# A change to a kernel

A Trainium2 kernel in Tile for eight cores. Each change is traced through the code before it is run; then its result is given, and at the end why.

## The inputs

From the reference program:

~~~python
D_MODEL = 1024
BATCH = 1
SEQ = 1024
DEPTH = 1
SB_HEADS = 16
SB_HEAD_DIM = 64
SB_WIDTH = SB_HEADS * SB_HEAD_DIM
SB_BLOCK = 128
GLA_HEADS = 4
GLA_KEY_WIDTH = D_MODEL // 2
GLA_VALUE_WIDTH = D_MODEL
GLA_DK = GLA_KEY_WIDTH // GLA_HEADS
GLA_DV = GLA_VALUE_WIDTH // GLA_HEADS
GLA_GATE_RANK = 16
GLA_GATE_TAU = 16.0
GLA_CHUNK = 64
D_FF = -(-8 * D_MODEL // (3 * 256)) * 256
RMS_EPS = 1e-6
IN_SIZES = (SB_WIDTH, SB_WIDTH, SB_WIDTH,
            GLA_KEY_WIDTH, GLA_KEY_WIDTH, GLA_VALUE_WIDTH, GLA_VALUE_WIDTH, GLA_GATE_RANK,
            D_MODEL, D_MODEL)
IN_WIDTH = sum(IN_SIZES)
kernel_name = "hybrid_stickbreak_gla_gated_block"
_drawn_inputs = setup_float32
def setup_float32(seed: int = 0) -> dict:
    key = jax.random.key(0)
    ks = jax.random.split(key, 16)
    f32 = jnp.float32
    nrm = lambda k, shape, fan_in: jax.random.normal(k, shape, f32) * (fan_in ** -0.5)
    gain = lambda k, shape: 1.0 + 0.02 * jax.random.normal(k, shape, f32)
    return {
        "x": jax.random.normal(ks[0], (BATCH, SEQ, D_MODEL), f32),
        "norm1_g": gain(ks[1], (DEPTH, D_MODEL)),
        "w_in": nrm(ks[2], (DEPTH, D_MODEL, IN_WIDTH), D_MODEL),
        "sb_q_norm_g": gain(ks[3], (DEPTH, SB_HEAD_DIM)),
        "sb_k_norm_g": gain(ks[4], (DEPTH, SB_HEAD_DIM)),
        "gla_gate_w2": nrm(ks[5], (DEPTH, GLA_GATE_RANK, GLA_KEY_WIDTH), GLA_GATE_RANK),
        "gla_gate_b": 0.1 * jax.random.normal(ks[6], (DEPTH, GLA_KEY_WIDTH), f32),
        "gla_out_norm_g": gain(ks[7], (DEPTH, GLA_DV)),
        "w_branch_sb": nrm(ks[8], (DEPTH, SB_WIDTH, D_MODEL), SB_WIDTH),
        "w_branch_gla": nrm(ks[9], (DEPTH, GLA_VALUE_WIDTH, D_MODEL), GLA_VALUE_WIDTH),
        "w_out": nrm(ks[10], (DEPTH, D_MODEL, D_MODEL), D_MODEL),
        "norm2_g": gain(ks[11], (DEPTH, D_MODEL)),
        "w_ffn_gate": nrm(ks[12], (DEPTH, D_MODEL, D_FF), D_MODEL),
        "w_ffn_up": nrm(ks[13], (DEPTH, D_MODEL, D_FF), D_MODEL),
        "w_ffn_down": nrm(ks[14], (DEPTH, D_FF, D_MODEL), D_FF),
    }
def setup_float32(seed=0):
    import zlib
    import numpy as np
    out = dict(_drawn_inputs(seed))
    spreads = {}
    factors = {'norm1_g': 3.243,
     'sb_q_norm_g': 22.578,
     'sb_k_norm_g': 29.11,
     'gla_gate_b': 3.792,
     'gla_out_norm_g': 8.0,
     'norm2_g': 11.349}
    for name, (base, spread) in spreads.items():
        noise = np.random.default_rng([zlib.crc32(name.encode()), seed]).standard_normal(out[name].shape)
        drawn = base * np.exp(spread * noise) if base else spread * noise
        out[name] = __import__('jax').numpy.asarray(drawn.astype(out[name].dtype))
    for name, factor in factors.items():
        out[name] = (out[name] * factor).astype(out[name].dtype)
    return out
def setup_inputs():
    return {k: jnp.asarray(v).astype(jnp.bfloat16) for k, v in setup_float32(0).items()}
~~~

## The kernel

This version passes the check below.

~~~python
from contextlib import ExitStack
import concourse.bass as bass
from concourse import mybir
F32 = mybir.dt.float32
BF = mybir.dt.bfloat16
FP = mybir.dt.float16
AF = mybir.ActivationFunctionType
ALU = mybir.AluOpType
AX = mybir.AxisListType
GROUPS = [list(range(8))]
EPS = 1e-6
SB0 = 14336
OT = SB0 + 4 * 4096 + 3 * 2080 + 4 * 2048
HT = OT + 2048
CW = HT + 16384
SL = [CW + 18688 + 16384 * j for j in range(3)]
XS = SL[2] + 16384
ON_ACT = ()
def input_shard_spec():
    four = ("core_a", "core_b")
    return {"gla_gate_w2": (None, None, four), "gla_gate_b": (None, four)}
def kernel(tc, ins, outs):
    nc = tc.nc
    out = outs[0]
    x = ins["x"][0]
    w_in = ins["w_in"][0].rearrange("(ko p) n -> p ko n", p=128)
    w_bsb = ins["w_branch_sb"][0].rearrange("(ko p) n -> p ko n", p=128)
    w_bgla = ins["w_branch_gla"][0].rearrange("(ko p) n -> p ko n", p=128)
    w_out = ins["w_out"][0].rearrange("(ko p) n -> p ko n", p=128)
    w_gate = ins["w_ffn_gate"][0].rearrange("(ko p) n -> p ko n", p=128)
    w_up = ins["w_ffn_up"][0].rearrange("(ko p) n -> p ko n", p=128)
    w_down = ins["w_ffn_down"][0].rearrange("(ko p) n -> p ko n", p=128)
    es = ExitStack()
    with es:
        pers = es.enter_context(tc.sbuf_pool(name="pers", bufs=1))
        big = es.enter_context(tc.sbuf_pool(name="big", bufs=1))
        KB = 1024
        ps = es.enter_context(tc.psum_pool(name="ps", bufs=1))
        idle = [0]
        def fill(t, lhsT, rhs=None):
            n, idle[0] = idle[0], 0
            for _ in range(n):
                if rhs is None:
                    tr(t[:, 0, :], lhsT[:], lhsT[:])
                else:
                    mm(t[:, 0:128], lhsT=lhsT[:], rhs=rhs[:], start=True, stop=True)
            return t
        def mm_ps():
            return fill(ps.tile([128, 512], F32, name="mm", tag="mm", bufs=3), bones, bones)
        def z_ps():
            return fill(ps.tile([128, 512], F32, name="z", tag="z", bufs=2), bones, bones)
        def tr_ps(dt):
            return fill(ps.tile([128, 8, 128], dt, name="tr", tag="tr", bufs=2), ident_f if dt == FP else ident_b)
        def o_ps():
            return fill(ps.tile([128, 512], F32, name="ops", tag="ops", bufs=1), bones, bones)
        ph1 = ExitStack()
        p1 = ph1.enter_context(tc.sbuf_pool(name="p1", bufs=1))
        def after(inst, prev):
            tc.add_manual_dep(inst.ins, prev.ins.name,
                              mybir.DependencyInfo(mybir.DependencyClass.NoSync, mybir.DependencyReason.DATA),
                              reason="act tables")
        last = {}
        def pinned(key, inst):
            if key in last:
                after(inst, last[key])
            last[key] = inst
            return inst
        def mm(*a, **k):
            return pinned("pe", nc.tensor.matmul(*a, **k))
        def tr(*a):
            return pinned("pe", nc.tensor.transpose(*a))
        def act(**k):
            return pinned("act", nc.scalar.activation(**k))
        def dve(what, **k):
            return pinned("dve", getattr(nc.vector, what)(**k))
        def pool(what, **k):
            return pinned("pool", getattr(nc.gpsimd, what)(**k))
        pid_s = nc.sync.partition_id()
        pid_g = nc.gpsimd.partition_id()
        ident_f = pers.tile([128, 128], FP, name="ident_f")
        ident_b = pers.tile([128, 128], BF, name="ident_b")
        ident_w = pers.tile([128, 128], F32, name="ident_w")
        ones = pers.tile([128, 128], F32, name="ones")
        nc.vector.memset(ones[:], 1.0)
        for idt in (ident_f, ident_b, ident_w):
            nc.gpsimd.affine_select(out=idt[:], in_=ones[:], pattern=[[-1, 128]], compare_op=ALU.is_equal,
                                    fill=0.0, base=0, channel_multiplier=1)
        nhalf = pers.tile([128, 16], F32, name="nhalf")
        nc.vector.memset(nhalf[:], -0.5)
        epst = pers.tile([128, 1], F32, name="epst")
        nc.vector.memset(epst[:], EPS)
        onesb = pers.tile([128, 1], BF, name="onesb")
        nc.vector.memset(onesb[:], 1.0)
        bones = pers.tile([128, 128], BF, name="bones")
        nc.vector.memset(bones[:], 0.0)
        for h in range(2):
            nc.vector.memset(bones[64 * h:64 * h + 64, 64 * h:64 * h + 64], 1.0)
        dmask = pers.tile([128, 32], F32, name="dmask")
        for b in range(4):
            nc.gpsimd.affine_select(out=dmask[32 * b:32 * b + 32, :], in_=ones[32 * b:32 * b + 32, 0:32],
                                    pattern=[[1, 32]], compare_op=ALU.is_ge, fill=0.0, base=0,
                                    channel_multiplier=-1)
        idle[0] = 36
        z_ps()
        xts = []
        def load_x(b):
            xt = big.tile([128, 1024], BF, name="xt%d" % b, offset=(0 if b < 4 else SL[2]) + 2 * (b % 4) * KB)
            nc.sync.dma_start(out=xt[:], in_=x[b * 128:(b + 1) * 128, :])
            xts.append(xt)
        w_row = big.tile([128, 8, 400], BF, name="w_row", offset=CW)
        w_t = [big.tile([128, 8, 128], BF, name="w_t%d" % j, offset=CW + 6400 + 2048 * j if j < 4 else 2048 * j) for j in range(6)]
        def col(dst, off):
            nc.sync.dma_start(out=dst, in_=w_in[:, :, bass.ds(off, 128)])
        load_x(0)
        g1 = pers.tile([128, 8], BF, name="g1")
        nc.scalar.dma_start(out=g1[:], in_=ins["norm1_g"][0].rearrange("(ko p) -> p ko", p=128))
        hd = pid_s // 2
        w_sk, w_sq, w_gk, w_gq, w_gs, w_gg = w_t
        load_x(1)
        col(w_row[:, :, 0:128], pid_s * 128 + 4096)
        nc.sync.dma_start(out=w_row[:, :, 128:144], in_=w_in[:, :, 6144:6160])
        load_x(2)
        load_x(3)
        col(w_row[:, :, 144:272], pid_s * 128 + 5120)
        load_x(4)
        col(w_row[:, :, 272:400], pid_s * 128 + 2048)
        for b in range(5, 8):
            load_x(b)
        col(w_sk[:], pid_s * 128 + 1024)
        col(w_sq[:], pid_s * 128)
        w2 = pers.tile([16, 128], BF, name="w2")
        nc.sync.dma_start(out=w2[:], in_=ins["gla_gate_w2"][0])
        gb = pers.tile([128, 1], BF, name="gb")
        nc.sync.dma_start(out=gb[:], in_=ins["gla_gate_b"][0].rearrange("(p o) -> p o", o=1))
        gqk = pers.tile([128, 2], BF, name="gqk")
        for j, nm in enumerate(("sb_q_norm_g", "sb_k_norm_g")):
            for h in range(2):
                nc.sync.dma_start(out=gqk[64 * h:64 * h + 64, j:j + 1],
                                    in_=ins[nm][0].rearrange("(p o) -> p o", o=1))
        gout = pers.tile([128, 128], BF, name="gout")
        half = pid_s % 2
        nc.sync.dma_start(out=gout[:], in_=ins["gla_out_norm_g"][0][bass.ds(half * 128, 128)].unsqueeze(0)
                            .to_broadcast([128, 128]))
        rmask = p1.tile([128, 4, 128], BF, name="rmask")
        nc.gpsimd.memset(rmask[:], 1.0)
        nc.gpsimd.memset(rmask[:, :, 0:1], 0.0)
        S = [p1.tile([128, 4, 128], BF, name="S%d" % hf) for hf in range(2)]
        for t in S:
            nc.gpsimd.memset(t[:], 0.0)
        ngb = pers.tile([128, 1], F32, name="ngb")
        gsc = pers.tile([128, 1], F32, name="gsc")
        g2 = pers.tile([128, 8], BF, name="g2")
        xo = pers.tile([128, 1024], BF, name="xo")
        col(w_gk[:], hd * 128 + 3584)
        col(w_gq[:], hd * 128 + 3072)
        nc.sync.dma_start(out=g2[:], in_=ins["norm2_g"][0].rearrange("(ko p) -> p ko", p=128))
        nc.sync.dma_start(out=xo[:], in_=x[bass.ds(pid_s * 128, 128), :])
        def rsqrt_mean(dst, ssum, n, w):
            nc.vector.tensor_scalar(out=dst, in0=ssum, scalar1=1.0 / n, scalar2=EPS, op0=ALU.mult, op1=ALU.add)
            nc.gpsimd.tensor_tensor(out=dst, in0=dst, in1=nhalf[:, 0:w], op=ALU.pow)
        hT = [big.tile([128, 8, 512], FP, name="hT%d" % hf, offset=HT + 8192 * hf) for hf in range(2)]
        osend = p1.tile([128, 8, 130], BF, name="osend")
        gsend = p1.tile([128, 8, 256], BF, name="gsend")
        og = pers.tile([128, 8, 130], BF, name="og")
        gall = pers.tile([128, 8, 256], BF, name="gall")
        oall = pers.tile([128, 8, 128], FP, name="oall")
        ss8 = pers.tile([128, 8], F32, name="ss8")
        oT = big.tile([128, 8, 128], FP, name="oT", offset=OT)
        cs = [big.tile([128, 4, 128], F32, name="cs%d" % hf, offset=XS + 12288 + 2048 * hf) for hf in range(2)]
        sqT = [p1.tile([128, 4, 128], FP, name="sqT%d" % hf) for hf in range(2)]
        skT = [p1.tile([128, 4, 128], FP, name="skT%d" % hf) for hf in range(2)]
        rks = [[p1.tile([128, 4, 2], F32, name="r%d%d" % (hf, j)) for j in range(2)] for hf in range(2)]
        dec = [p1.tile([128, 4, 1], F32, name="dec%d" % hf) for hf in range(2)]
        E = [{nm: p1.tile([128, 4, 128], BF, name="%s%d" % (nm, hf)) for nm in ("k128", "k64", "kD", "qD", "qi", "kl")}
             for hf in range(2)]
        sq4 = pers.tile([128, 4], F32, name="sq4")
        rg = pers.tile([128, 4], F32, name="rg")
        D = {}
        st = {}
        state = [None]
        count = {}
        steps = {}
        def step(*names):
            def reg(fn):
                for nm in names:
                    steps[nm[0]] = (fn, nm[1:])
                return fn
            return reg
        def slot(key, n):
            count[key] = count.get(key, -1) + 1
            return count[key] % n
        flat = lambda t: t[:].rearrange("p a b -> p (a b)")
        def blkview(t, blk):
            return flat(t).rearrange("p (n l) -> p n l", l=blk)
        def dtile():
            return big.tile([128, 4, 128], F32, name="d", offset=XS + 2048 * slot("d", 4))
        def mean(dst, ssum, n):
            dve("tensor_scalar", out=dst, in0=ssum, scalar1=1.0 / n, scalar2=EPS, op0=ALU.mult, op1=ALU.add)
        def rsqrt(dst, w):
            pool("tensor_tensor", out=dst, in0=dst, in1=nhalf[:, 0:w], op=ALU.pow)
        def t_proj(w, hf):
            pp = mm_ps()
            for ko in range(8):
                mm(pp[:], lhsT=w[:, ko, :], rhs=hT[hf][:, ko, :], start=ko == 0, stop=ko == 7)
            return pp
        blocks = range(8)
        halves = range(2)
        pairs = [(f, j) for f in range(2) for j in range(2)]
        @step(*[("sq%d" % b, b) for b in blocks])
        def _(b):
            junk = big.tile([128, 1024], BF, name="junk", offset=12 * KB)
            D["ss", b] = p1.tile([128, 1], F32, name="ss", tag="ss", bufs=8)
            act(out=junk[:], in_=xts[b][:], func=AF.Square, accum_out=D["ss", b][:])
        @step(*[("rs%d" % b, b) for b in blocks])
        def _(b):
            D["rs", b] = p1.tile([128, 1], F32, name="rs", tag="rs", bufs=8)
            mean(D["rs", b][:], D["ss", b][:], 1024)
        @step(*[("pw%d" % b, b) for b in blocks])
        def _(b):
            rsqrt(D["rs", b][:], 1)
        @step(*[("xn%d" % b, b) for b in blocks])
        def _(b):
            D["xn", b] = big.tile([128, 1024], FP, name="xn", offset=(8 + 2 * slot("xn", 2)) * KB)
            dve("tensor_scalar", out=D["xn", b][:], in0=xts[b][:], scalar1=D["rs", b][:], scalar2=None, op0=ALU.mult)
        @step(*[("T%d" % b, b) for b in blocks])
        def _(b):
            tp = D["T", b] = tr_ps(FP)
            for ko in range(8):
                tr(tp[:, ko, :], D["xn", b][:, ko * 128:(ko + 1) * 128], ident_f[:])
            D["nT"] = D.get("nT", 0) + 1
            if D["nT"] == 8:
                col(w_gg[:], pid_s * 128 + 7184)
                col(w_gs[:], pid_s * 128 + 6160)
        @step(*[("ht%d" % b, b) for b in blocks])
        def _(b):
            if b in ON_ACT:
                if b == ON_ACT[0]:
                    D["g1f"] = pers.tile([128, 8], F32, name="g1f")
                    dve("tensor_copy", out=D["g1f"][:], in_=g1[:])
                for ko in range(8):
                    act(out=hT[b // 4][:, ko, b % 4 * 128:b % 4 * 128 + 128], in_=D["T", b][:, ko, :], func=AF.Copy,
                        scale=D["g1f"][:, ko:ko + 1])
                return
            dve("tensor_tensor", out=hT[b // 4][:, :, b % 4 * 128:b % 4 * 128 + 128], in0=D["T", b][:],
                in1=g1[:].unsqueeze(2).to_broadcast([128, 8, 128]), op=ALU.mult)
        @step(*[("A%d" % b, b, 0) for b in blocks], *[("R%d" % b, b, 1) for b in blocks])
        def _(b, j):
            pp = D["rows", b, j] = mm_ps()
            c0, c1 = ((0, 144), (144, 400))[j]
            for ko in range(8):
                mm(pp[:, 0:c1 - c0], lhsT=hT[b // 4][:, ko, b % 4 * 128:b % 4 * 128 + 128], rhs=w_row[:, ko, c0:c1],
                   start=ko == 0, stop=ko == 7)
        @step(*[("ga%d" % b, b) for b in blocks])
        def _(b):
            D["gv", b] = p1.tile([128, 144], BF, name="gvlr", tag="gvlr", bufs=8)
            act(out=D["gv", b][:], in_=D["rows", b, 0][:, 0:144], func=AF.Copy)
        @step(*[("gb%d" % b, b) for b in blocks])
        def _(b):
            D["rv", b] = p1.tile([128, 256], FP, name="rsv", tag="rsv", bufs=8)
            act(out=D["rv", b][:], in_=D["rows", b, 1][:, 0:256], func=AF.Copy)
        @step(*[("lr%d" % f, f) for f in halves])
        def _(f):
            tp = D["lr", f] = tr_ps(BF)
            for b in range(4):
                tr(tp[0:16, b, :], D["gv", 4 * f + b][:, 128:144], ident_b[:])
        @step(*[("lre%d" % f, f) for f in halves])
        def _(f):
            D["lrT", f] = p1.tile([16, 4, 128], BF, name="lrT", tag="lrT", bufs=1)
            act(out=D["lrT", f][:], in_=D["lr", f][0:16, 0:4, :], func=AF.Copy)
        @step(*[("cum%d" % f, f) for f in halves])
        def _(f):
            D["cum", f] = mm_ps()
            mm(D["cum", f][:], lhsT=w2[:], rhs=D["lrT", f][:], start=True, stop=True)
        @step(*[("sp%d" % f, f) for f in halves])
        def _(f):
            if f == D.setdefault("first sp", f):
                dve("tensor_scalar", out=ngb[:], in0=gb[:], scalar1=-1.0, scalar2=None, op0=ALU.mult)
            D["sp", f] = dtile()
            act(out=flat(D["sp", f]), in_=D["cum", f][:], func=AF.Softplus, scale=-1.0, bias=ngb[:])
        @step(*[("cs%d" % f, f) for f in halves])
        def _(f):
            dve("tensor_tensor_scan", out=flat(cs[f]), data0=flat(rmask), data1=flat(D["sp", f]), initial=0.0,
                op0=ALU.mult, op1=ALU.add)
        @step(*[("d%s%d" % (c, f), c, f) for c in "ABCD" for f in halves])
        def _(c, f):
            blk, pos = {"A": (128, 63), "B": (64, 31), "C": (32, 15), "D": (128, 127)}[c]
            d = D["d", c, f] = dtile()
            v = blkview(cs[f], blk)
            (pool if c == "A" else dve)("tensor_tensor", out=blkview(d, blk), in0=v,
                                        in1=v[:, :, pos:pos + 1].to_broadcast([128, 512 // blk, blk]),
                                        op=ALU.subtract)
            if c == "C":
                dve("tensor_scalar", out=flat(d), in0=flat(d), scalar1=1280.0, scalar2=-1280.0, op0=ALU.min,
                    op1=ALU.max)
        def expo(out_, in_, sc):
            act(out=out_, in_=in_, func=AF.Exp, scale=sc)
        @step(*[("e%s%d" % (c, f), c, f) for c in "ABCDq" for f in halves])
        def _(c, f):
            e = E[f]
            if c == "q":
                expo(e["qi"][:], cs[f][:], -1.0 / 16)
                expo(dec[f][:], cs[f][:, :, 127:128], -1.0 / 16)
                return
            d = D["d", c, f]
            if c == "C":
                expo(e["kD"][:], d[:], 1.0 / 16)
                expo(e["qD"][:], d[:], -1.0 / 16)
            elif c == "D":
                expo(e["kl"][:], d[:], 1.0 / 16)
            else:
                blk = 128 if c == "A" else 64
                h = blk // 2
                ev, dv = blkview(e["k%d" % blk], blk), blkview(d, blk)
                expo(ev[:, :, 0:h], dv[:, :, 0:h], 1.0 / 16)
                expo(ev[:, :, h:blk], dv[:, :, h:blk], -1.0 / 16)
        @step(*[("SP%d%d" % p, *p) for p in pairs])
        def _(f, j):
            D["SP", f, j] = t_proj((w_sk, w_sq)[j], f)
        @step(*[("sk%d%d" % p, *p) for p in pairs])
        def _(f, j):
            D["sq", f, j] = p1.tile([128, 512], BF, name="sqk", tag="sqk", bufs=2)
            act(out=D["sq", f, j][:], in_=D["SP", f, j][:], func=AF.Square)
        @step(*[("ev%d%d" % p, *p) for p in pairs])
        def _(f, j):
            if j == 1:
                dve("tensor_copy", out=flat(sqT[f]), in_=D["SP", f, j][:])
                return
            if f == D.setdefault("first ev", f):
                dve("tensor_tensor", out=gsc[:], in0=gqk[:, 0:1], in1=gqk[:, 1:2], op=ALU.mult)
                dve("tensor_scalar", out=gsc[:], in0=gsc[:], scalar1=0.125, scalar2=None, op0=ALU.mult)
            D["kp", f] = big.tile([128, 4, 128], F32, name="kp%d" % f, offset=XS + 8192 + 2048 * f)
            dve("tensor_scalar", out=flat(D["kp", f]), in0=D["SP", f, j][:], scalar1=gsc[:], scalar2=None,
                op0=ALU.mult)
        @step(*[("sm%d%d" % p, *p) for p in pairs])
        def _(f, j):
            qs = D["sm", f, j] = o_ps()
            for b in range(4):
                mm(qs[:, 2 * b:2 * b + 2], lhsT=D["sq", f, j][:, b * 128:(b + 1) * 128],
                   rhs=bones[:, 0:128:64], start=True, stop=True)
        @step(*[("rr%d%d" % p, *p) for p in pairs])
        def _(f, j):
            mean(rks[f][j][:].rearrange("p a b -> p (a b)"), D["sm", f, j][:, 0:8], 64)
        @step(*[("pr%d%d" % p, *p) for p in pairs])
        def _(f, j):
            rv = rks[f][j][:].rearrange("p a b -> p (a b)")
            rsqrt(rv, 8)
            if j == 1:
                pool("tensor_scalar", out=rv, in0=rv, scalar1=-1.0, scalar2=None, op0=ALU.mult)
        @step(*[("rk%d" % f, f) for f in halves])
        def _(f):
            D["rk", f] = p1.tile([128, 4, 2, 64], FP, name="rkb", tag="rkb", bufs=1)
            pool("tensor_copy", out=D["rk", f][:], in_=rks[f][0][:].unsqueeze(3).to_broadcast([128, 4, 2, 64]))
        @step(*[("key%d" % f, f) for f in halves])
        def _(f):
            bc = D["bc", f] = mm_ps()
            for b in range(4):
                mm(bc[:, b * 128:(b + 1) * 128], lhsT=D["rk", f][:, b].rearrange("p h d -> p (h d)"),
                   rhs=ident_f[:], start=True, stop=True)
        @step(*[("kT%d" % f, f) for f in halves])
        def _(f):
            dve("tensor_tensor", out=flat(skT[f]), in0=flat(D["kp", f]), in1=D["bc", f][:], op=ALU.mult)
        @step(*[("gp%d%d" % p, *p) for p in pairs])
        def _(f, j):
            D["gp", f, j] = t_proj((w_gk, w_gq)[j], f)
        @step(*[("ge%d%d" % p, *p) for p in pairs])
        def _(f, j):
            t = D["g", f, j] = p1.tile([128, 4, 128], BF, name="gkq%d" % j, tag="gkq%d" % j, bufs=2)
            act(out=flat(t), in_=D["gp", f, j][:], func=AF.Copy, scale=(1.0, 128.0 ** -0.5)[j])
        @step(*[("pk%d" % f, f, 0) for f in halves], *[("pq%d" % f, f, 1) for f in halves])
        def _(f, j):
            src = D["g", f, j]
            for blk in (128, 64):
                h = blk // 2
                sl = (slice(0, h), slice(h, blk))[j]
                ev = blkview(E[f]["k%d" % blk], blk)[:, :, sl]
                dve("tensor_tensor", out=ev, in0=ev, in1=blkview(src, blk)[:, :, sl], op=ALU.mult)
            for nm in (("kD", "kl"), ("qD",))[j]:
                dve("tensor_tensor", out=E[f][nm][:], in0=E[f][nm][:], in1=src[:], op=ALU.mult)
        @step(*[("pi%d" % f, f) for f in halves])
        def _(f):
            pool("tensor_tensor", out=E[f]["qi"][:], in0=E[f]["qi"][:], in1=D["g", f, 1][:], op=ALU.mult)
        @step(*[("s64%d" % f, f) for f in halves])
        def _(f):
            s64, kq = mm_ps(), E[f]["k128"]
            D["s64", f] = s64
            for c in range(4):
                mm(s64[0:64, c * 64:(c + 1) * 64], lhsT=kq[:, c, 0:64], rhs=kq[:, c, 64:128], start=True, stop=True)
        @step(*[("e64%d" % f, f) for f in halves])
        def _(f):
            act(out=S[f][0:64, :, 64:128], in_=D["s64", f][0:64, 0:256].rearrange("p (c i) -> p c i", c=4),
                func=AF.Copy)
        @step(*[("s32%d" % f, f) for f in halves])
        def _(f):
            s32, kq = mm_ps(), E[f]["k64"]
            D["s32", f] = s32
            for c in range(4):
                for hh in range(2):
                    o0 = 64 * hh
                    mm(s32[o0:o0 + 32, c * 32:(c + 1) * 32], lhsT=kq[:, c, o0:o0 + 32],
                       rhs=kq[:, c, o0 + 32:o0 + 64], start=True, stop=True)
        @step(*[("e32%d" % f, f) for f in halves])
        def _(f):
            for hh in range(2):
                o0 = 64 * hh
                act(out=S[f][o0:o0 + 32, :, o0 + 32:o0 + 64],
                    in_=D["s32", f][o0:o0 + 32, 0:128].rearrange("p (c i) -> p c i", c=4), func=AF.Copy)
        @step(*[("sD%d" % f, f) for f in halves])
        def _(f):
            sD = D["sD", f] = mm_ps()
            for c in range(4):
                for b in range(4):
                    mm(sD[32 * b:32 * b + 32, c * 32:(c + 1) * 32], lhsT=E[f]["kD"][:, c, 32 * b:32 * b + 32],
                       rhs=E[f]["qD"][:, c, 32 * b:32 * b + 32], start=True, stop=True, tile_position=(0, 32 * b))
        @step(*[("eDD%d" % f, f) for f in halves])
        def _(f):
            for b in range(4):
                sl = slice(32 * b, 32 * b + 32)
                dve("tensor_tensor", out=S[f][sl, :, sl], in0=D["sD", f][sl, 0:128].rearrange("p (c i) -> p c i", c=4),
                    in1=dmask[sl].unsqueeze(1).to_broadcast([32, 4, 32]), op=ALU.mult)
        @step(*[("kl%d" % f, f) for f in halves])
        def _(f):
            tp = D["klp", f] = tr_ps(BF)
            for c in range(4):
                tr(tp[:, c, :], E[f]["kl"][:, c, :], ident_b[:])
        @step(*[("kle%d" % f, f) for f in halves])
        def _(f):
            D["klr", f] = p1.tile([128, 4, 128], BF, name="klr", tag="klr", bufs=2)
            act(out=D["klr", f][:], in_=D["klp", f][:, 0:4, :], func=AF.Copy)
        @step(*[("up%d" % f, f) for f in halves])
        def _(f):
            up = D["up", f] = mm_ps()
            for c in range(4 - f):
                mm(up[:, c * 128:(c + 1) * 128], lhsT=D["klr", f][:, c, :], rhs=D["gv", 4 * f + c][:, 0:128],
                   start=True, stop=True)
        @step(*[("us%d" % f, f) for f in halves])
        def _(f):
            D["us", f] = p1.tile([128, 4, 128], F32, name="us", tag="us", bufs=1)
            n = 4 - f
            act(out=D["us", f][:, 0:n, :], in_=D["up", f][:].rearrange("p (c i) -> p c i", c=4)[:, 0:n, :],
                func=AF.Copy)
        @step(*[("st%d%d" % (f, c), f, c) for f in halves for c in range(4 - f)])
        def _(f, c):
            cur = D["us", f][:, c, :]
            sb = p1.tile([128, 128], BF, name="stb", tag="stb", bufs=7)
            if state[0] is not None:
                t = p1.tile([128, 128], F32, name="state", tag="state", bufs=2)
                pool("tensor_scalar", out=t[:], in0=state[0], scalar1=dec[f][:, c, :], scalar2=None, op0=ALU.mult)
                pool("tensor_tensor", out=t[:], in0=t[:], in1=cur, op=ALU.add)
                cur = t[:]
            pool("tensor_copy", out=sb[:], in_=cur)
            st[4 * f + c] = sb
            state[0] = cur
        @step(*[("si%d" % f, f) for f in halves])
        def _(f):
            sr = D["sr", f] = p1.tile([128, 4, 128], BF, name="sr", tag="sr", bufs=2)
            for b in range(4):
                act(out=sr[:, b, :], in_=D["rv", 4 * f + b][:, 0:128], func=AF.Sigmoid)
        @step(*[("sma%d" % f, f, 0) for f in halves], *[("smb%d" % f, f, 2) for f in halves])
        def _(f, b0):
            sr = D["sr", f]
            for b in (b0, b0 + 1):
                pool("tensor_tensor", out=sr[:, b, :], in0=sr[:, b, :], in1=D["rv", 4 * f + b][:, 0:128], op=ALU.mult)
        @step(*[("smc%d" % f, f) for f in halves])
        def _(f):
            sr = D["sr", f]
            pool("tensor_tensor", out=sr[:], in0=sr[:], in1=gout[:].unsqueeze(1).to_broadcast([128, 4, 128]),
                 op=ALU.mult)
        @step(*[("out%d" % f, f) for f in halves])
        def _(f):
            op = D["out", f] = mm_ps()
            for c4 in range(4):
                c = 4 * f + c4
                dst = op[:, c4 * 128:(c4 + 1) * 128]
                mm(dst, lhsT=S[f][:, c4, :], rhs=D["gv", c][:, 0:128], start=True, stop=c == 0)
                if c > 0:
                    mm(dst, lhsT=E[f]["qi"][:, c4, :], rhs=st[c - 1][:], start=False, stop=True)
        @step(*[("oq%d" % f, f) for f in halves])
        def _(f):
            opv = D["out", f][:].rearrange("p (c i) -> p c i", c=4)
            for c4 in range(4):
                osq = p1.tile([128, 128], BF, name="osq", tag="osq", bufs=2)
                act(out=osq[:], in_=opv[:, c4, :], func=AF.Square, accum_out=ss8[:, 4 * f + c4:4 * f + c4 + 1])
            D["ob", f] = p1.tile([128, 4, 128], BF, name="ob", tag="ob", bufs=1)
            act(out=D["ob", f][:], in_=opv, func=AF.Copy)
        @step(*[("om%d" % f, f) for f in halves])
        def _(f):
            cl = slice(4 * f, 4 * f + 4)
            pool("tensor_tensor", out=osend[:, cl, 0:128], in0=D["ob", f][:], in1=D["sr", f][:], op=ALU.mult)
            pool("tensor_copy", out=osend[:, cl, 128], in_=ss8[:, cl])
            pool("tensor_tensor", out=osend[:, cl, 129], in0=ss8[:, cl], in1=osend[:, cl, 128], op=ALU.subtract)
        @step(*[("G%d%d" % p, *p) for p in pairs])
        def _(j, f):
            D["G", j, f] = t_proj((w_gg, w_gs)[j], f)
        @step(*[("Ge%d%d" % p, *p) for p in pairs])
        def _(j, f):
            act(out=gsend[:, 4 * f:4 * f + 4, 128 * j:128 * j + 128],
                in_=D["G", j, f][:].rearrange("p (c i) -> p c i", c=4), func=AF.Sigmoid)
        PO = SB0 + 4 * 4096
        TO = PO + 3 * 2080
        pieces = [(i, c) for i in blocks for c in range(1 + i // 4)]
        heads = [(i, h) for i in blocks for h in halves]
        @step(*[("z%d%d" % p, *p) for p in pieces])
        def _(i, c):
            if c == 0:
                for h in range(2):
                    D["nb", i, h] = big.tile([128, 1024], F32, name="nb", offset=SB0 + 4096 * slot("nb", 4))
            wc = min(512, 128 * (i + 1) - 512 * c)
            D["z", i, c] = zs = [z_ps(), z_ps()]
            for h in range(2):
                hp = slice(64 * h, 64 * h + 64)
                mm(zs[h][:, 0:wc], lhsT=sqT[i // 4][hp, i % 4, :], rhs=skT[c][hp, 0:wc // 128, :],
                   start=True, stop=True)
        @step(*[("g%d%d%d" % (i, c, h), i, c, h) for i, c in pieces for h in halves])
        def _(i, c, h):
            wc = min(512, 128 * (i + 1) - 512 * c)
            act(out=D["nb", i, h][:, 512 * c:512 * c + wc], in_=D["z", i, c][h][:, 0:wc], func=AF.Sigmoid,
                scale=rks[i // 4][1][:, i % 4, h:h + 1])
        @step(*[("mk%d%d" % p, *p) for p in heads])
        def _(i, h):
            W = 128 * (i + 1)
            nb = D["nb", i, h]
            pool("affine_select", out=nb[:, W - 128:W], in_=nb[:, W - 128:W], pattern=[[-1, 128]],
                 compare_op=ALU.is_gt, fill=1.0, base=0, channel_multiplier=1)
        @step(*[("sc%d%d" % p, *p) for p in heads])
        def _(i, h):
            W = 128 * (i + 1)
            P = D["P", i, h] = big.tile([128, 1025], FP, name="P", offset=PO + 2080 * slot("P", 3))
            pinned("dve", nc.vector.memset(P[:, W:W + 1], 1.0))
            rev = D["nb", i, h][:, 0:W][:, ::-1]
            dve("tensor_tensor_scan", out=P[:, 0:W][:, ::-1], data0=rev, data1=rev, initial=1.0,
                op0=ALU.mult, op1=ALU.min)
        @step(*[("su%d%d" % p, *p) for p in heads])
        def _(i, h):
            W = 128 * (i + 1)
            P = D["P", i, h]
            w = D["w", i, h] = big.tile([128, 1024], FP, name="w", offset=2048 * slot("w", 4))
            dve("tensor_tensor", out=w[:, 0:W], in0=P[:, 1:W + 1], in1=P[:, 0:W], op=ALU.subtract)
        @step(*[("B%d%d" % p, *p) for p in heads])
        def _(i, h):
            tp = D["B", i, h] = tr_ps(FP)
            for j in range(i + 1):
                tr(tp[:, j, :], D["w", i, h][:, j * 128:(j + 1) * 128], ident_f[:])
        @step(*[("we%d%d" % p, *p) for p in heads])
        def _(i, h):
            wT = D["wT", i, h] = big.tile([128, 8, 128], FP, name="wT", offset=TO + 2048 * slot("wT", 4))
            act(out=wT[:, 0:i + 1, :], in_=D["B", i, h][:, 0:i + 1, :], func=AF.Copy)
        @step(*[("C%d" % i, i) for i in blocks])
        def _(i):
            op = D["C", i] = o_ps()
            for j in range(i + 1):
                for h in range(2):
                    mm(op[64 * h:64 * h + 64, 0:128], lhsT=D["rv", j][:, 128 + 64 * h:192 + 64 * h],
                       rhs=D["wT", i, h][:, j, :], start=j == 0, stop=j == i)
        @step(*[("ce%d" % i, i) for i in blocks])
        def _(i):
            act(out=oT[:, i, :], in_=D["C", i][:, 0:128], func=AF.Copy)
        def load(ap, off, nk=8, nn=1024):
            t = big.tile([128, 8192], BF, name="wr", offset=off)
            v = t[:].rearrange("p (k n) -> p k n", k=nk)
            nc.sync.dma_start(out=v, in_=ap)
            return v
        def t_mm(wv, rhs, n):
            pp = mm_ps()
            for q in range(4):
                c0 = n * 512 + q * 128
                for ko in range(8):
                    mm(pp[:, q * 128:(q + 1) * 128], lhsT=wv[:, ko, c0:c0 + 128], rhs=rhs[:, ko, :],
                       start=ko == 0, stop=ko == 7)
            return pp, pp[:].rearrange("p (c i) -> p c i", c=4)
        @step(("q4",))
        def _():
            dve("tensor_reduce", out=sq4[:], in_=og[:, :, 128:130].rearrange("p (h a) c -> p h a c", a=2),
                axis=AX.XY, op=ALU.add)
            mean(rg[:], sq4[:], 256)
        @step(("pg",))
        def _():
            rsqrt(rg[:], 4)
        @step(("on",))
        def _():
            ogn = D["ogn"] = big.tile([128, 8, 128], BF, name="ogn", offset=8 * KB)
            for h in range(4):
                sl = slice(2 * h, 2 * h + 2)
                dve("tensor_scalar", out=ogn[:, sl, :], in0=og[:, sl, 0:128], scalar1=rg[:, h:h + 1], scalar2=None,
                    op0=ALU.mult)
        @step(("oT",))
        def _():
            tp = D["ogp"] = tr_ps(BF)
            for ko in range(8):
                tr(tp[:, ko, :], D["ogn"][:, ko, :], ident_b[:])
        @step(("oTe",))
        def _():
            D["ogT"] = big.tile([128, 8, 128], BF, name="ogT", offset=10 * KB)
            dve("tensor_copy", out=D["ogT"][:], in_=D["ogp"][:])
            D["t1"] = big.tile([128, 8, 128], BF, name="t1", offset=12 * KB)
        @step(("xt",))
        def _():
            tp = D["xt"] = tr_ps(BF)
            for ko in range(8):
                tr(tp[:, ko, :], xo[:, ko * 128:(ko + 1) * 128], ident_b[:])
        @step(("xte",))
        def _():
            xT = D["xT"] = big.tile([128, 8, 128], BF, name="xT", offset=CW + 16384)
            act(out=xT[:], in_=D["xt"][:], func=AF.Copy)
        @step(("bg0", 0), ("bg1", 1))
        def _(n):
            D["bg", n] = t_mm(wbg, D["ogT"], n)[1]
        @step(("t10", 0), ("t11", 1))
        def _(n):
            cl = slice(4 * n, 4 * n + 4)
            dve("tensor_tensor", out=D["t1"][:, cl, :], in0=D["bg", n], in1=gall[:, cl, 0:128], op=ALU.mult)
        ORDER = """
        sq0 rs0 sq1 pw0 xn0 rs1 pw1 W1 T0 xn1 ht0 W8 T1 sq2 ht1 W7 A0 sq3 rs2 ga0 pw2 W5 A1 rs3 pw3 xn2 ga1 sq4 xn3
        W6 T2 T3 ht2 R1 sq5 rs4 ht3 pw4 A2 R2 gb1 rs5 xn4 ga2 pw5 sq6 xn5 T4 sq7 A3 rs6 ht4 pw6 T5 gb2 SP00 ga3 xn6
        rs7 ht5 pw7 xn7 lr0 sk00 ev00 T6 lre0 sm00 A4 ht6 T7 ga4 A5 rr00 ht7 pr00 A6 ga5 cum0 ga6 A7 sp0 rk0 SP10
        ga7 cs0 lr1 sk10 gp11 dC0 dA0 lre1 ev10 dB0 sm10 cum1 ge11 rr10 SP11 pr10 sp1 eC0 cs1 gp00 ev11 sk11 dD0 eB0
        eD0 sm11 gp10 rr11 eq0 pr11 ge00 eA0 eq1 pk0 R7 dA1 ge10 pi1 dC1 key0 eA1 kl0 R4 gb7 kle0 kT0 rk1 eC1 dD1
        up0 z70 dB1 key1 us0 kT1 eB1 st00 st01 eD1 pq1 gb4 g700 pk1 xt xte W17 gp01 st02 st03 g701 s641 kl1 ge01 z71 kle1
        pq0 pi0 R3 g711 g710 s640 mk71 gb3 sc71 mk70 W3 z60 e640 e641 g600 W4 up1 sD0 R0 g601 us1 eDD0 z61 st10 gb0
        R6 g611 sc70 si0 SP01 st11 gb6 g610 su70 mk60 mk61 sc60 smb0 z50 sk01 s321 R5 st12 g500 e321 g501 sm01 ev01
        B70 sma0 gb5 z51 rr01 si1 su71 G11 smc0 su60 g511 g510 sc61 we70 sma1 B60 smb1 Ge11 B71 we60 su61 mk51 z40
        smc1 sc51 s320 we71 B61 sD1 G01 mk50 g401 pr01 g400 sc50 e320 we61 z41 out0 su50 Ge01 su51 C6 g410 g411 mk40
        eDD1 oq0 B50 mk41 z30 sc41 B51 out1 ce6 om0 g301 C7 sc40 g300 G10 ce7 we51 mk31 mk30 sc31 oq1 z20 su31 G00
        su40 g201 om1 su41 g200 sc30 Ge10 we50 mk21 X1 mk20 su30 W1 z10 Ge00 sc21 B40 g101 B30 C5 we40 mk11 sc20
        g100 Xg W2 B41 ce5 sc11 mk10 we30 z00 we41 q4 W4 B31 pg su21 g001 W3 C4 g000 su20 we31 sc10 B21 mk01 ce4
        mk00 su10 W1 B20 we21 sc01 C3 su01 B10 su11 we20 on ce3 W5 B01 we10 C2 we01 sc00 B11 oT ce2 su00 we11 B00 C1
        oTe we00 ce1 W5 C0 bg1 ce0 X2 bg0 t11 t10
        """.split()
        def run(names):
            for nm in names:
                if nm[0] == "W":
                    idle[0] = int(nm[1:])
                else:
                    fn, args = steps[nm]
                    fn(*args)
        run(ORDER[:34])
        wbg = load(w_bgla, SL[0])
        sends = {"X1": (og, osend), "Xg": (gall, gsend), "X2": (oall, oT)}
        at = sorted(ORDER.index(nm) for nm in sends)
        run(ORDER[34:at[0]])
        with tc.collective(replica_groups=GROUPS, shared_outs=[og[:], gall[:], oall[:]], sems=3) as cc:
            sems = dict(zip(sends, cc.sems))
            trigs = []
            for nm in ORDER[at[0]:at[2] + 1]:
                if nm in sends:
                    dst, src = sends[nm]
                    inc = cc.remote_dma_broadcast_einops(dst[:], src[:], remote_sem=sems[nm],
                                                         rearrange="R p S f -> S p R f")
                    trigs.append(cc.last_trigger)
                    cc.wait_inc(sems[nm], inc, acquire=[dst[:]])
                else:
                    run([nm])
        run(ORDER[at[2] + 1:])
        ph1.close()
        p2 = es.enter_context(tc.sbuf_pool(name="p2", bufs=1, reuse_waits="tile"))
        wbs = load(w_bsb, SL[1])
        wo = load(w_out, SL[2])
        t1 = D["t1"]
        xT = D["xT"]
        g2f = p2.tile([128, 8], F32, name="g2f")
        nc.vector.tensor_copy(out=g2f[:], in_=g2[:])
        xTg = p2.tile([128, 8, 128], BF, name="xTg")
        nc.vector.tensor_tensor(out=xTg[:], in0=xT[:], in1=g2[:].unsqueeze(2).to_broadcast([128, 8, 128]),
                                op=ALU.mult)
        def groups(pp, k, lhs, rhs, early):
            for k0, k1 in ((0, early), (early, 8)):
                for q in range(k):
                    for ko in range(k0, k1):
                        mm(pp[:, q * 128:(q + 1) * 128], lhsT=lhs(q, ko), rhs=rhs[:, ko, :],
                           start=(ko == 0 if early == 8 else q + ko == 0),
                           stop=(ko == 7 if early == 8 else q + ko == k + 6))
        SPLIT = [[(0, 2), (2, 4)], [(0, 2), (2, 3), (3, 4)]]
        mT = p2.tile([128, 8, 128], BF, name="mT")
        for c0, c1 in ((0, 4), (4, 6), (6, 7), (7, 8)):
            pp = mm_ps()
            cl, w = slice(c0, c1), c1 - c0
            for c in range(c0, c1):
                for ko in range(8):
                    mm(pp[:, (c - c0) * 128:(c - c0 + 1) * 128], lhsT=wbs[:, ko, c * 128:(c + 1) * 128],
                       rhs=oall[:, ko, :], start=ko == 0, stop=ko == 7)
            mt = p2.tile([128, 4, 128], F32, name="mt", tag="mt", bufs=2)
            nc.vector.tensor_tensor(out=mt[:, 0:w], in0=pp[:, 0:w * 128].rearrange("p (c i) -> p c i", c=w),
                                    in1=gall[:, cl, 128:256], op=ALU.mult)
            nc.vector.tensor_tensor(out=mT[:, cl, :], in0=mt[:, 0:w], in1=t1[:, cl, :], op=ALU.add)
        x2g = p2.tile([128, 8, 128], BF, name="x2g")
        x2h = p2.tile([128, 8, 128], FP, name="x2h")
        x2q = p2.tile([128, 8, 128], BF, name="x2q")
        for c0, c1 in ((0, 4), (4, 6), (6, 7), (7, 8)):
            pp = z_ps() if c0 == 6 else mm_ps()
            w = c1 - c0
            pv = pp[:, 0:w * 128].rearrange("p (c i) -> p c i", c=w)
            if c0 == 0:
                groups(pp, 4, lambda q, ko: wo[:, ko, q * 128:q * 128 + 128], mT, 6)
            for c in range(c0, c1):
                if c0:
                    for ko in range(8):
                        mm(pp[:, (c - c0) * 128:(c - c0 + 1) * 128], lhsT=wo[:, ko, c * 128:(c + 1) * 128],
                           rhs=mT[:, ko, :], start=ko == 0, stop=ko == 7)
            for c in range(c0, c1):
                nc.vector.scalar_tensor_tensor(out=x2g[:, c, :], in0=pv[:, c - c0, :], scalar=g2f[:, c:c + 1],
                                               in1=xTg[:, c, :], op0=ALU.mult, op1=ALU.add)
            cl = slice(c0, c1)
            x2 = p2.tile([128, 4, 128], F32, name="x2", tag="x2", bufs=2)
            nc.vector.tensor_tensor(out=x2[:, 0:w], in0=pv, in1=xT[:, cl, :], op=ALU.add)
            nc.scalar.activation(out=x2q[:, cl, :], in_=x2[:, 0:w], func=AF.Square)
            nc.gpsimd.tensor_copy(out=x2h[:, cl, :], in_=x2[:, 0:w])
        chunks = [(n * 512, 512) for n in range(5)] + [(2560, 256)]
        GU = [XS, CW, HT, HT - 16384, HT - 32768, XS]
        def row_rms():
            s2 = o_ps()
            for ko in range(8):
                mm(s2[:, 0:1], lhsT=x2q[:, ko, :], rhs=onesb[:], start=ko == 0, stop=ko == 7)
            rs2 = p2.tile([128, 1], F32, name="rs2")
            rsqrt_mean(rs2[:], s2[:, 0:1], 1024, 1)
            dg = p2.tile([128, 128], F32, name="dg")
            nc.vector.tensor_scalar(out=dg[:], in0=ident_w[:], scalar1=rs2[:], scalar2=None, op0=ALU.mult)
            return dg
        def spread(dg):
            R_ps = o_ps()
            mm(R_ps[:, 0:128], lhsT=ones[:], rhs=dg[:], start=True, stop=True)
            R = p2.tile([128, 128], F32, name="R")
            nc.vector.tensor_copy(out=R[:], in_=R_ps[:, 0:128])
            return R
        gate = []
        def load_gu(n):
            f0, fw = chunks[n]
            t = big.tile([128, 2, 8, fw], BF, name="gu%d" % n, offset=GU[n])
            for j, wsrc in enumerate((w_gate, w_up)):
                a = nc.sync.dma_start(out=t[:, j], in_=wsrc[:, :, f0:f0 + fw])
                if n == 2:
                    gate.append(a)
                    tc.add_manual_dep(a.ins, trigs[1 + j].ins.name,
                                      mybir.DependencyInfo(mybir.DependencyClass.Sync, mybir.DependencyReason.DATA),
                                      reason="the exchange goes first")
                elif n > 2:
                    after(a, gate[-1])
            return t
        def load_d(n):
            t = big.tile([128, 22, 256], BF, name="wd%d" % n, offset=[SL[0], SL[1], SL[2], CW][n])
            after(nc.sync.dma_start(out=t[:], in_=w_down[:, :, n * 256:(n + 1) * 256]), gate[-1])
            return t
        gus = [load_gu(n) for n in range(5)]
        wds = []
        aT = p2.tile([128, 22, 128], BF, name="aT")
        for n, (f0, fw) in enumerate(chunks):
            k = fw // 128
            gp, upp = mm_ps(), mm_ps()
            for j, pp in ((0, gp), (1, upp)):
                if n == 0 and j == 1:
                    dg = row_rms()
                groups(pp, k, lambda q, ko: gus[n][:, j, ko, q * 128:(q + 1) * 128], x2g, 6 if n + j == 0 else 8)
            if n == 0:
                R = spread(dg)
                gus.append(load_gu(5))
                wds += [load_d(n_) for n_ in range(3)]
            if n == 1:
                wds.append(load_d(3))
            Rb = R[:].unsqueeze(1).to_broadcast([128, k, 128])
            gr = p2.tile([128, 4, 128], F32, name="gr", tag="gr", bufs=2)
            nc.vector.tensor_tensor(out=gr[:, 0:k], in0=gp[:, 0:fw].rearrange("p (c i) -> p c i", c=k), in1=Rb,
                                    op=ALU.mult)
            sl_ = p2.tile([128, 4, 128], F32, name="silu", tag="silu", bufs=2)
            nc.scalar.activation(out=sl_[:, 0:k], in_=gr[:, 0:k], func=AF.Silu)
            ur = p2.tile([128, 4, 128], F32, name="ur", tag="ur", bufs=2)
            nc.vector.tensor_tensor(out=ur[:, 0:k], in0=upp[:, 0:fw].rearrange("p (c i) -> p c i", c=k), in1=Rb,
                                    op=ALU.mult)
            nc.vector.tensor_tensor(out=aT[:, 4 * n:4 * n + k, :], in0=sl_[:, 0:k], in1=ur[:, 0:k], op=ALU.mult)
        fin = p2.tile([128, 1024], BF, name="fin")
        cols = [(0, 256), (256, 256), (512, 256), (768, 128), (896, 128)]
        trig = {}
        OUT = {0: [(0, 256)], 256: [(256, 512)], 512: [], 768: [], 896: [(512, 768), (768, 1024)]}
        rx = big.tile([128, 8, 1024], BF, name="rx", offset=HT)
        with tc.collective(replica_groups=GROUPS, shared_outs=[rx[:]], sems=len(cols)) as cc:
            for (c0, cw), sem in zip(cols, cc.sems):
                sl = slice(c0, c0 + cw)
                wv, w0 = wds[c0 // 256], c0 % 256
                yp = z_ps()
                for k2 in range(22):
                    mm(yp[:, 0:cw], lhsT=aT[:, k2, :], rhs=wv[:, k2, w0:w0 + cw], start=k2 == 0, stop=k2 == 21)
                    if k2 == 0:
                        for j in range(cw // 128):
                            mm(yp[:, j * 128:(j + 1) * 128], lhsT=x2h[:, c0 // 128 + j, :], rhs=ident_f[:],
                               start=False, stop=False)
                nc.vector.tensor_copy(out=fin[:, sl], in_=yp[:, 0:cw])
                dst = rx[:, :, sl]
                inc = cc.remote_dma_broadcast_einops(dst, fin[:, sl], remote_sem=sem, repeat="R p f -> S p R f")
                cc.wait_inc(sem, inc, acquire=[dst])
                trig[c0] = cc.last_trigger
                for o0, o1 in OUT[c0]:
                    a = nc.sync.dma_start(out=out[0, :, o0:o1].rearrange("(r p) f -> p r f", p=128),
                                          in_=rx[:, :, o0:o1])
                    if o0 == 512:
                        tc.add_manual_dep(a.ins, trig[768].ins.name,
                                          mybir.DependencyInfo(mybir.DependencyClass.Sync,
                                                               mybir.DependencyReason.DATA),
                                          reason="the last send goes first")
~~~

## The check

Each version is built for the chip and then run in the instruction-level simulator with its race detector on. The run must end, and the outputs must be finite and agree with the reference within bounds. A version can fail by a data race, a semaphore race, a deadlock, NaN or inf, wrong values, a read of memory that it has not written, or a refusal by the build. The simulator fills memory that was never written with NaN and refuses most reads of bytes that still belong to an earlier tile. Tile gives a tile its slot at its first write; tiles of one tag take their slots in the order in which the code first writes them, while other ready work may be reordered; a deadlock over slots is found when the kernel is built.

## Change 1, to the kernel above

~~~diff
--- before.py
+++ after.py
@@ -1,5 +1,6 @@
 from contextlib import ExitStack
 import concourse.bass as bass
+from concourse.replica_groups import CoreAddress, get_dma_mask_from_physical, logical_to_physical_core_id
 from concourse import mybir
 F32 = mybir.dt.float32
 BF = mybir.dt.bfloat16
@@ -754,6 +755,9 @@
                 wds += [load_d(n_) for n_ in range(3)]
             if n == 1:
                 wds.append(load_d(3))
+            if n == 3:
+                rx = big.tile([128, 8, 1024], BF, name="rx", offset=HT)
+                nc.gpsimd.memset(rx[:], 0.0)
             Rb = R[:].unsqueeze(1).to_broadcast([128, k, 128])
             gr = p2.tile([128, 4, 128], F32, name="gr", tag="gr", bufs=2)
             nc.vector.tensor_tensor(out=gr[:, 0:k], in0=gp[:, 0:fw].rearrange("p (c i) -> p c i", c=k), in1=Rb,
@@ -766,12 +770,8 @@
             nc.vector.tensor_tensor(out=aT[:, 4 * n:4 * n + k, :], in0=sl_[:, 0:k], in1=ur[:, 0:k], op=ALU.mult)
         fin = p2.tile([128, 1024], BF, name="fin")
         cols = [(0, 256), (256, 256), (512, 256), (768, 128), (896, 128)]
-        trig = {}
-        OUT = {0: [(0, 256)], 256: [(256, 512)], 512: [], 768: [], 896: [(512, 768), (768, 1024)]}
-        rx = big.tile([128, 8, 1024], BF, name="rx", offset=HT)
         with tc.collective(replica_groups=GROUPS, shared_outs=[rx[:]], sems=len(cols)) as cc:
-            for (c0, cw), sem in zip(cols, cc.sems):
-                sl = slice(c0, c0 + cw)
+            for c0, cw in cols:
                 wv, w0 = wds[c0 // 256], c0 % 256
                 yp = z_ps()
                 for k2 in range(22):
@@ -780,16 +780,17 @@
                         for j in range(cw // 128):
                             mm(yp[:, j * 128:(j + 1) * 128], lhsT=x2h[:, c0 // 128 + j, :], rhs=ident_f[:],
                                start=False, stop=False)
-                nc.vector.tensor_copy(out=fin[:, sl], in_=yp[:, 0:cw])
-                dst = rx[:, :, sl]
-                inc = cc.remote_dma_broadcast_einops(dst, fin[:, sl], remote_sem=sem, repeat="R p f -> S p R f")
-                cc.wait_inc(sem, inc, acquire=[dst])
-                trig[c0] = cc.last_trigger
-                for o0, o1 in OUT[c0]:
-                    a = nc.sync.dma_start(out=out[0, :, o0:o1].rearrange("(r p) f -> p r f", p=128),
-                                          in_=rx[:, :, o0:o1])
-                    if o0 == 512:
-                        tc.add_manual_dep(a.ins, trig[768].ins.name,
-                                          mybir.DependencyInfo(mybir.DependencyClass.Sync,
-                                                               mybir.DependencyReason.DATA),
-                                          reason="the last send goes first")
+                nc.vector.tensor_copy(out=fin[:, c0:c0 + cw], in_=yp[:, 0:cw])
+            for arm in tc.SwitchCoreId([mybir.EngineType.Pool]):
+                rank = arm.logical % 8
+                phys = [logical_to_physical_core_id(arm.logical - rank + r, arm.node_id_4) for r in range(8)]
+                root = CoreAddress.from_physical(phys[0])
+                masks = [get_dma_mask_from_physical(p, phys[0]) for p in phys]
+                for (c0, cw), sem in zip(cols, cc.sems):
+                    sl = slice(c0, c0 + cw)
+                    cc.remote_dma(rx[:, rank, sl], fin[:, sl], remote_sem=sem, pid=root.pnc, routing_id=root.rid,
+                                  dma_engine_mask=masks[rank])
+                    if rank == 0:
+                        cc.wait_inc(sem, sum(bin(m).count("1") for m in masks), acquire=[rx[:, :, sl]])
+            for o0, o1 in ((0, 256), (256, 512), (512, 768), (768, 1024)):
+                nc.sync.dma_start(out=out[0, :, o0:o1].rearrange("(r p) f -> p r f", p=128), in_=rx[:, :, o0:o1])
~~~

### Trace

1. The diff, hunk by hunk.
   - Import: adds `CoreAddress`, `get_dma_mask_from_physical` and `logical_to_physical_core_id`.
   - Feed-forward loop: at `n == 3`, `rx` is created at `offset=HT`, [128, 8, 1024] bf16, and zeroed by `nc.gpsimd.memset`.
   - Tail head: `trig`, `OUT` and the old creation of `rx` go. The loop no longer pairs each column range with a semaphore.
   - Tail body: the broadcast, `wait_inc`, the per-range output DMAs and the manual edge on `trig[768]` go.
   - New tail: after all five columns are in `fin`, `tc.SwitchCoreId([Pool])` runs one arm per core. Each arm issues five `cc.remote_dma` into `rx[:, rank, sl]` at `root`. Only `rank == 0` waits. Then four output DMAs read `rx` on every core.

2. Is the space under `rx` free at `n == 3`? `rx` takes 8*1024*2 = 16384 bytes, from HT to CW. The earlier tenant is `gu2`: `GU[2]` is HT, and its size is 2*8*512*2 = 16384 bytes. Its last readers are the matmuls of trip `n == 2`, traced before the memset. `gu3` ends at HT and `gu5` sits at XS. `wd3` starts at CW and takes 22*256*2 = 11264 bytes upwards. No live neighbour overlaps, so the memset only waits for `gu2`'s release.

3. Can GpSimd do this write? The operand is SBUF, bf16, 128 partitions, a plain memset. The Trainium skill's PSUM page bars GpSimd only from PSUM. This closes.

4. Can a peer's data land in core 0's `rx` before core 0 zeroes it? The memset is traced before `with tc.collective(... shared_outs=[rx[:]] ...)`, and `rx` is named there as the buffer peers write. A collective has ready signals that peers wait for, and a ready signal for `rx` must follow the local write of `rx`. The body of `collective` is left out, so the exact edge is not visible. The same edge guarded the old tail against late readers of `gu2`. No printed line shows it missing.

5. The matmuls and the `fin` copies. `yp = z_ps()` has tag `z`, two buffers, five trips: slots 0, 1, 0, 1, 0. Trip 3 needs the copy of trip 1, `nc.vector.tensor_copy(out=fin[:, c0:c0 + cw], in_=yp[:, 0:cw])`, which depends on no send. The ranges 0-256, 256-512, 512-768, 768-896 and 896-1024 cover all 1024 columns, so every byte of `fin` is written before the arms read it. Slots close without a cycle.

6. What does a core put into `fin`? `wds[c0 // 256]` holds output columns of `w_down`, and `aT` holds this core's 128 rows. So `fin` is [128 rows, 1024 columns] for rows 128*rank onward. `rx[:, rank, :]` at the root is that row block, and the output view `"(r p) f -> p r f"` puts slot r at rows 128r. Rank 0 fills slot 0, rank 3 slot 3, rank 7 slot 7. On core 0 all eight slots get the right data.

7. The destinations inside each arm. `phys` lists the eight members of the group containing `arm.logical`, and `root` is built from `phys[0]`. With logical 5, rank is 5, the base is 0, and the root is member 0. The slots `rx[:, rank, sl]` differ between ranks, so no two senders write the same bytes. The column ranges are disjoint as well.

8. Semaphore counts on the root. There is one semaphore per range, five in all, matching `sems=len(cols)`. Each sender raises `sem` at the root once per range. The wait is `sum(bin(m).count("1") for m in masks)`, the set engine bits of all eight masks, while each sender passes `masks[rank]`. The Trainium skill's DMA page says each participating engine's last descriptor posts a +1. With one increment per masked engine the full sum means all eight have landed. Nothing else increments that semaphore, so there is no early pass. How `remote_dma` turns a mask into increments is left out. The old code took its count from the call's return value; this one computes it, and no printed line contradicts it.

9. Can the switch deadlock? Root arm: send range 0, wait, send range 1, wait, up to range 4. The others send five times with no wait. Core 7 never depends on core 0 beyond readiness, so every wait of the root gets its increments. This closes. The other seven cores receive no increment on their semaphores, so the absent wait leaves nothing unconsumed there.

10. Do the output DMAs follow the wait on the root? `cc.wait_inc(... acquire=[rx[:, :, sl]])` sits in an arm. The DMAs on SP read `rx` after the switch in the trace, and a conditional block is scheduled as one unit. The read depends on the acquire of each range. The removed manual edge only placed the output DMA with `o0 == 512` behind a send; its purpose was order for speed, since the acquire carries the data.

11. What do the output DMAs read on cores 1 to 7? The statement `nc.sync.dma_start(out=out[0, :, o0:o1]..., in_=rx[:, :, o0:o1])` is outside the arms and has no rank condition. Every send has `pid=root.pnc`, so on core 3 nothing arrives; even its own `fin` goes only to the root. The sole writer of core 3's `rx` is `nc.gpsimd.memset(rx[:], 0.0)`. That makes the read legal, not uninitialised, and the values finite. Core 3 therefore writes 1024 by 1024 zeros into its `out`.

12. Does that matter? In the old tail, `remote_dma_broadcast_einops(dst, fin[:, sl], ...)` gave all eight cores every row block, and every core wrote the whole output. The check asks that "the outputs" agree with the reference. Whether it takes the output of core 0 alone or of each core is left out. If each core is compared, seven of eight are all zero, against a reference holding the residual `x` of unit spread plus further terms: far outside any bound. If core 0 alone is read, step 6 makes it right.

13. Rest of the tail. The Trainium skill's hang page warns of crossbar transposes next to remote writes; no DMA transpose is in this kernel. The data written by Pool and read by SP crosses engines through Tile's semaphores.

14. Weighing. Space, slots, counts, waits and reads close on the printed lines, apart from the mask count, which rests on unseen code. The one definite change of meaning is step 11: seven cores emit zeros where each emitted the full result. Nothing fails earlier by race, hang or unwritten read. The forecast is wrong values on the cores other than the root, with a real chance of a pass should only core 0's output be compared.

Verdict before the run: it gives wrong values (chance of passing: 42 in 100).

### Result

The version passed the check.

## Why change 1 passed

A near version read memory that it had not written, or went out of bounds:

~~~text
concourse.bass_interp.WorkerFailure: Worker process crashed during simulation: 3 (exit code 1), 5 (exit code 1)
Worker 3 raised RuntimeError: Attempt to read data for sbuf tensor rx_2287 (id: 296) accessed memory that's potentially conflicting with
- gu2_1841 (line 727, id: 265)
(The other workers' errors are in this exception's `raised`, and on stderr.)
~~~

From that version to this one:

~~~diff
--- before.py
+++ after.py
@@ -756,4 +756,7 @@
             if n == 1:
                 wds.append(load_d(3))
+            if n == 3:
+                rx = big.tile([128, 8, 1024], BF, name="rx", offset=HT)
+                nc.gpsimd.memset(rx[:], 0.0)
             Rb = R[:].unsqueeze(1).to_broadcast([128, k, 128])
             gr = p2.tile([128, 4, 128], F32, name="gr", tag="gr", bufs=2)
@@ -768,5 +771,4 @@
         fin = p2.tile([128, 1024], BF, name="fin")
         cols = [(0, 256), (256, 256), (512, 256), (768, 128), (896, 128)]
-        rx = big.tile([128, 8, 1024], BF, name="rx", offset=HT)
         with tc.collective(replica_groups=GROUPS, shared_outs=[rx[:]], sems=len(cols)) as cc:
             for c0, cw in cols:
~~~

The riskiest place is the four output DMAs, which run on every core: `nc.sync.dma_start(out=out[0, :, o0:o1]..., in_=rx[:, :, o0:o1])`. Every send now goes to `root`, so on seven cores no data arrives in `rx`. `nc.gpsimd.memset(rx[:], 0.0)` closes the gap: each core first-writes all 16384 bytes of every partition, so `rx` takes the place of `gu2` at `HT`, and the reads find zeros.

The near version lacks that memset. Workers 3 and 5, both non-root, crashed; the one error printed, worker 3's, is a read of `rx_2287` whose bytes still conflicted with `gu2_1841`, the tile at the same `HT`. The rule is in the check's text (most reads of bytes that still belong to an earlier tile are refused) and in the message. In the kernel before the change the broadcast wrote every core's `rx`.

On core 0, slot `rank` gets rows `128*rank` onward. `cc.wait_inc` holds no engine; the reads after the join wait for the largest count over the arms, with the other arms padded up to it. So core 0's reads follow the data and the other cores do not hang.

The pass shows that zeros from seven cores do not fail the comparison; likely only the root's output is compared. Nothing is run on a chip.

The trace in hindsight. Step 14 went wrong. Step 12 rightly left open whether the check "takes the output of core 0 alone or of each core"; step 14 still put the forecast on the second reading. The code pointed the other way: it sends only to `root`, waits only under `if rank == 0`, and zeroes `rx` solely so that the other cores' reads are legal, which is a design for one core's result. That is a hint, not proof; the comparison rule itself is not printed.

Step 9 is false in detail: "send range 0, wait, send range 1, wait". The `wait_inc` executes nothing there, and the sends do not stop. Its remark that the absent wait on the other cores leaves nothing unconsumed missed that the join pads them up to the root's count. Step 10's order holds through the acquire that it names, which is met by that count at the join; that a conditional block is scheduled as one unit is not what makes the reads wait for the data. Step 11 did find the memset's role correctly.

To carry over. When a broadcast is replaced by sends to one root, check that every core which still reads the receive buffer has written it under that tile's name, and separately which core's output the check compares.
